# A change to a kernel

A Trainium2 kernel in raw Bass. Each change is traced through the code before it is run; then its result is given, and at the end why.

## The inputs

From the reference program:

~~~python
D_MODEL = 1024
BATCH = 1
SEQ = 256
DEPTH = 2
RET_HEADS = 4
RET_DK = 128
RET_DV = 128
FOX_HEADS = 8
FOX_DH = 64
D_FF = 2816
CHUNK = 128
Q_BLOCK = 128
ROPE_BASE = 10000.0
EPS = 1e-6
RET_QK = RET_HEADS * RET_DK
RET_V = RET_HEADS * RET_DV
FOX_W = FOX_HEADS * FOX_DH
IN_SPLITS = (RET_QK, RET_QK, RET_V, RET_V, FOX_W, FOX_W, FOX_W, FOX_HEADS, D_MODEL, D_MODEL)
IN_COLS = sum(IN_SPLITS)
GRID_W = 64
CTX_LEN = 256
HEAD_DIM = 64
A_Q_HEADS = 16
A_KV_HEADS = 4
A_GROUP = A_Q_HEADS // A_KV_HEADS
WINDOW = 128
BLOCK = 128
B_HEADS = D_MODEL // (2 * HEAD_DIM)
N_EXPERTS = 16
N_GROUPS = 4
GROUP_SIZE = N_EXPERTS // N_GROUPS
TOP_K = 2
GROUP_SCORE_K = 2
D_EXPERT = D_MODEL // 2
ROPE_THETA = 10000.0
N_A_LAYERS = (DEPTH + 1) // 2
N_B_LAYERS = DEPTH // 2
DEEPNORM_ALPHA = (2 * DEPTH) ** 0.25
DEEPNORM_BETA = (8 * DEPTH) ** -0.25
LN_EPS = 1e-6
SUBLN_EPS = 1e-5
NEG_INF = -1e30
ATTN_SCALE = HEAD_DIM ** -0.5
F32 = jnp.float32
_drawn_inputs = setup_inputs
def setup_inputs(seed=0):
    out = dict(first_inputs(seed))
    for name, value in second_inputs(seed + 1).items():
        if name != "x":
            out[name + "_2"] = value
    return out
def setup_inputs(seed=0):
    import zlib
    import numpy as np
    out = dict(_drawn_inputs(seed))
    spreads = {}
    factors = {'norm_ffn1': 3.225,
     'ret_norm': 16.758,
     'norm_ffn2': 3.668,
     'b_ada_2': 3.131,
     'sink_a_2': 56.348,
     'lambda_b_2': 6.026,
     'subln_b_2': 124.097,
     'b_forget': 3.361,
     'norm_final': 3.169}
    for name, (base, spread) in spreads.items():
        noise = np.random.default_rng([zlib.crc32(name.encode()), seed]).standard_normal(out[name].shape)
        drawn = base * np.exp(spread * noise) if base else spread * noise
        out[name] = __import__('jax').numpy.asarray(drawn.astype(out[name].dtype))
    for name, factor in factors.items():
        out[name] = (out[name] * factor).astype(out[name].dtype)
    return out
~~~

## The kernel

This version passes the check below. Parts that the changes do not touch are left out, as marked.

~~~python
from contextlib import ExitStack
import numpy as np
import concourse.bass as bass
from concourse import mybir
P = 128
D = 1024
FF = 2816
NE = 16
DE = 512
ALU = mybir.AluOpType
ACT = mybir.ActivationFunctionType
F32 = mybir.dt.float32
# ... lines 13 to 17 left out
ALPHA = 4.0 ** 0.25
# ... lines 19 to 59 left out
        self.handle, self.known, self.n, self.seen = handle, known, 0, {}
    def up(self, event=None, by=1):
        self.n += by
        if event is not None:
            self.also(event)
        return self.handle, by
    def also(self, event):
        assert event not in self.seen, event
        self.seen[event] = self.n
    def at(self, event):
        return self.handle, (1 if self.known is None else self.known[event])
    def last(self):
        return self.handle, self.n
# ... lines 73 to 75 left out
    def wait_ge(self, handle, value):
        if self.met.get(id(handle), 0) < value:
            self.met[id(handle)] = value
            self.e.wait_ge(handle, value)
# ... lines 80 to 86 left out
SUB = 1024
NSPLIT = 5
# ... lines 89 to 95 left out
def build(nc, A, out, consts, decay, known):
    with ExitStack() as ctx:
# ... lines 98 to 100 left out
        def count(name):
            counts[name] = Count(ctx.enter_context(nc.semaphore(name)), None if known is None else known[name])
            return counts[name]
# ... lines 104 to 108 left out
        XL = sb("XL", [P, 2, D])
        XC = sb("XC", [P, 2, D])
        HB = sb("HB", [P, 2, D])
        GB = sb("GB", [P, 2, D])
        SC = sb("SC", [P, 13700])
        CN = sb("CN", [P, sum(w for _, w in CONSTS)])
        SM = sb("SM", [P, 1340])
        CNT = sb("CNT", [P, 24], U32)
# ... lines 117 to 119 left out
        PS = [ctx.enter_context(nc.psum_tensor(f"PS{i}", [P, 512], F32)) for i in range(8)]
        HD = nc.dram_tensor("HD", [512, D], F32, kind="Internal").ap()
        MOD = nc.dram_tensor("MOD", [2, 2, 6144], F32, kind="Internal").ap()
        YD = nc.dram_tensor("YD", [NE * 512, D], F32, kind="Internal").ap()
        pe, act, dve, pool = (count(n) for n in ("pe_done", "act_done", "dve_done", "pool_done"))
        hi_done, lo_done = count("weight_hi_done"), count("weight_lo_done")
        raw_in = [count(f"weight_landed{i}") for i in range(NRAW)]
        first_in, const_in, ctx_in, fill_in, end_in, out_in = (count(n) for n in (
            "first_landed", "consts_landed", "ctx_landed", "fill_landed", "last_gains_landed", "out_landed"))
        bias_in, hid_in, fold_in, g1_in, g2_in = ([count(f"{n}{i}") for i in range(2)] for n in (
            "mod_bias_landed", "hidden_rows_landed", "fold_rows_landed", "attention_gate_landed", "expert_gate_landed"))
        x_in, mod_out, gain_in, hd_out, yd_out, yd_end, xg_in, yf_in, yg_in = ([count(f"{n}{i}") for i in range(2)] for n in (
            "x_landed", "mod_stored", "gain_landed", "hd_stored", "yd_stored", "yd_last_stored", "xg_landed",
            "first_results_landed", "second_results_landed"))
        more_pe, more_act, more_dve, more_gate, more_up, more_xg, more_yd = (count(f"more_{n}") for n in (
            "pe_done", "act_done", "dve_done", "gate_landed", "up_landed", "xg_landed", "yd_stored"))
        more_down = [count(f"more_down_landed{i}") for i in range(2)]
        C, at = {}, 0
# ... lines 138 to 140 left out
        ident = C["ident"]
# ... lines 142 to 173 left out
        def half_of(t, v):
            return t[:, 512 * v:512 * v + 512]
        bank = {}
        freed = [[] for _ in range(8)]
        chunks, parts, of = [], [], {}
# ... lines 179 to 181 left out
        def plan(name, w, k0, nk, c0, ncol, gain, whole=False):
            n, ks, mine = len(chunks), max(1, SUB // ncol), []
# ... lines 184 to 212 left out
        def until(m):
            ends = [b for b in edge if b > m]
            end = min(turn_of(m) + NSPLIT, turn_of(ends[0]) if ends else len(splits))
# ... lines 216 to 223 left out
        def chunk_cuts(m):
            n, k, nk = parts[m]
            w, k0, _, _, ncol, gain = chunks[n]
# ... lines 227 to 235 left out
        def hi_parts(e, q, m, most=NSPLIT):
            for _ in range(min(most, until(m) - split_hi[0])):
                i = split_hi[0]
                j = splits[i]
                split_hi[0] += 1
                n = parts[j][0]
                q.wait_ge(raw_in[n % NRAW].handle, 16 * (n // NRAW + 1))
                if i >= NSPLIT:
                    q.wait_ge(*pe.at(f"used {splits[i - NSPLIT]}"))
                for c, g in chunk_cuts(j):
                    e.activation(HI[:, i % NSPLIT, c], raw_of(j)[:, c], ACT.Copy,
                                 scale=1.0 if g is None else g).then_inc(*hi_done.up())
                hi_done.also(j)
        def lo_parts(e, q, m, most=NSPLIT):
            for _ in range(min(most, until_low(m) - split_lo[0])):
                i = split_lo[0]
                j = splits[i]
                split_lo[0] += 1
                q.wait_ge(*hi_done.at(j))
                for c, g in chunk_cuts(j):
                    hi = HI[:, i % NSPLIT, c].bitcast(F32)
                    if g is None:
                        e.tensor_tensor(LO[:, i % NSPLIT, c], raw_of(j)[:, c], hi, ALU.subtract).then_inc(*lo_done.up())
                    else:
                        e.scalar_tensor_tensor(LO[:, i % NSPLIT, c], raw_of(j)[:, c], g, hi, ALU.mult,
                                               ALU.subtract).then_inc(*lo_done.up())
                lo_done.also(j)
        def load_chunks(e, q, m, end=None):
# ... lines 264 to 290 left out
        def pe_free(q, b):
            for c, event in freed[b]:
                q.wait_ge(*c.at(event))
        def pe_gemm(e, q, name, w, k0, nk, c0, ncol, xh, xl, tiles, banks, first, last, gain=None):
            for m in plan(name, w, k0, nk, c0, ncol, gain):
# ... lines 296 to 298 left out
                for i, t in enumerate(tiles):
# ... lines 300 to 303 left out
                    for j in range(kk):
                        h, ll = tile(xh, t)[:, k + j, :], tile(xl, t)[:, k + j, :]
                        end = last and k + j == nk - 1
# ... lines 307 to 314 left out
        def pe_proj(e, q, name, w, c0, ncol, xh, xl, tiles, banks, gain=None):
# ... lines 316 to 320 left out
        def pe_by_tile(e, q, name, w, c0, xh, xl, tiles, banks, ready, gain=None):
            mine = of.get(name) or [m for k0 in (0, 4) for m in plan(name, w, k0, 4, c0, 512, gain)]
# ... lines 323 to 356 left out
        def every(src, n, at=0):
# ... lines 358 to 376 left out
        def spread_rows(row):
            return row.partition_broadcast(P).rearrange("p a n -> p (a n)")
# ... lines 379 to 495 left out
        def pe_ffn_out(e, q, s, w_out, j):
# ... lines 497 to 503 left out
            for k0 in range(0, pc // P, 2):
                for m in plan(f"{s} out {j}", w_out, c0 // P + k0, 2, 0, D, None):
# ... lines 506 to 508 left out
                    first = j == 0 and k == 0
# ... lines 510 to 521 left out
        def pe_ffn_end(e, q, s, w_out, c0, gh, gl):
            mine = plan(f"{s} out 5", w_out, c0 // P, 2, 0, D, None)
# ... lines 524 to 1303 left out
        def dve_fold_step(e, q, s, which, step, G, B, T):
            if step == 0:
                q.wait_ge(*fold_in[which].at(f"{s} fold rows {which}"))
                q.wait_ge(*gain_in[0].at(f"b {s}"))
                q.wait_ge(*gain_in[1].at(f"g {s}"))
                if which:
                    q.wait_ge(*dve.at(f"{s} fold 0"))
                e.scalar_tensor_tensor(T, G, 1.0, GB[:, 0, :], ALU.add, ALU.mult).then_inc(*dve.up(f"{s} scaled {which}"))
            if step == 1:
                q.wait_ge(*dve.at(f"{s} scaled {which}"))
                e.tensor_tensor(B, B, T, ALU.add).then_inc(*dve.up())
            if step == 2:
                e.scalar_tensor_tensor(G, G, 1.0, GB[:, 1, :], ALU.add, ALU.mult).then_inc(*dve.up(f"{s} fold {which}"))
# ... lines 1317 to 1322 left out
        def dve_add_half(e, q, s, g, h, u, src, gate):
            xs = half_of(stream(g), h)
            e.tensor_tensor(u, src, half_of(gate, h), ALU.mult).then_inc(*dve.up(f"{s} gated {g}{h}"))
            q.wait_ge(*dve.last())
            e.scalar_tensor_tensor(xs, xs, ALPHA, u, ALU.mult, ALU.add).then_inc(*dve.up(f"{s} added {g}{h}"))
            q.wait_ge(*dve.last())
            e.bn_stats(stat[:, 16 * g + 6 * h:16 * g + 6 * h + 6], xs).then_inc(*dve.up())
# ... lines 1330 to 1368 left out
        HBS = [HB[:, 0, :], HB[:, 1, :]]
# ... lines 1370 to 1385 left out
        def pe_attn_a(e, q):
# ... lines 1387 to 1417 left out
            for i in range(n + 5):
                if i == 16:
                    rot3 = Banks([0, 1, 2, 3, 4])
                if i < n:
# ... lines 1422 to 1425 left out
                    for v, u in enumerate(pair):
                        qq, kk = a_q4[64 * v:64 * v + 64, m, t * P:t * P + P], a_k4[64 * v:64 * v + 64, m // 2, :]
                        B = PS[bank[f"{s} qk {u}"]]
# ... lines 1429 to 1656 left out
        def dve_attn_out(e, q, l):
            s, tiles = f"o{l}", O_TILES[l]
            def gate(t, h):
# ... lines 1660 to 1662 left out
            def fold(which):
# ... lines 1664 to 1717 left out
        x_g0, x_g1, x_y0, x_y1, x_f0, x_f1, x_f2, x_f3, x_s2 = carve(*[1024] * 8, 64, at=2048, limit=10628)
        x_g, x_y, x_fold = [x_g0, x_g1], [x_y0, x_y1], [(x_f0, x_f2), (SC[:, 10628:11652], SC[:, 11652:12676])]
        x_fold_t = SC[:, 12676:13700]
# ... lines 1721 to 1727 stand in the diff
        def by_result(x):
            return x.rearrange("p (k t) -> p k t", k=2)[:, :, 0:2]
        x_row = [x_y1[:, P * i:P * i + P] for i in range(8)]
        x_sel = x_f3[:, 512:592]
        x_tid = [x_f3[:, 64 * i:64 * i + 64] for i in range(8)]
# ... lines 1733 to 1736 left out
        X_TILES = [4, 2]
# ... lines 1738 to 1749 left out
        def dve_places(e, q, l):
            s, NT, w = f"m{l}", X_TILES[l], 16 * X_COLS[l]
            row, col, sl = (x.rearrange("p (k t) -> p k t", k=2)[:, :, 0:NT] for x in (x_gs[:, 0:8], x_gsel[:, 0:8], x_s2[:, 4:12]))
# ... lines 1753 to 1760 left out
            row, col = (x.rearrange("p (k t) -> p k t", k=2) for x in (x_gs[:, 0:8], x_gsel[:, 0:8]))
# ... lines 1762 to 1779 left out
        def dve_list(e, q, l):
# ... lines 1781 to 1808 left out
            q.wait_ge(*dve.last())
            e.tensor_tensor(CNT[:, 8:16], step[:, 0:8], step[:, 8:16], ALU.subtract).then_inc(*dve.up())
# ... lines 1811 to 1819 stand in the diff
                if i + 1 < MORE[l]:
                    further(e, q, l, mine, one, i=i + 1, last=last)
                elif last:
                    last(i + 1)
                if end:
                    end()
            with e.Else():
                q.met = dict(met)
# ... lines 1828 to 1846 stand in the diff
                if l == 0:
                    for t, h in each:
                        if t:
                            if h == 0:
# ... lines 1851 to 1856 stand in the diff
                else:
                    for t, h in each:
                        x = pe_add_late(e, q, l, 1, t, h, False, last)
                        if last:
                            x.then_inc(pe.handle, 1)
                return x
            def more(i, last):
# ... lines 1864 to 1870 stand in the diff
                    x = e.matmul(PS[4 + 2 * t + h][:, :], hot, y, start=False, stop=last)
                    if last:
                        x.then_inc(pe.handle, 1)
                return x
            def close(i):
                if i == 0:
                    late(True)
                elif l:
                    more(i - 1, True)
                else:
# ... lines 1881 to 1888 stand in the diff
            def turn_hot(i, s, b, c0):
                if l and i == 0:
                    q.wait_ge(*dve.at(f"{s} hot"))
                else:
                    q.wait_ge(*more_dve.at(f"{s} hot"))
                for t in range(2):
                    x = e.matmul(PS[b][:, c0 + P * t:c0 + P * t + P], x_hot_more[:, P * t:P * t + P], ident, start=True,
                                 stop=True, is_transpose=True)
                x.then_inc(*more_pe.up(f"{s} hot T"))
            def one(i, s, prev):
                q.wait_ge(*more_xg.at(f"{s} x"))
                if prev and l == 0:
                    q.wait_ge(*more_dve.at(f"{prev} gated"))
                    q.wait_ge(*more_act.at(f"{prev} y in"))
                for k, b in enumerate(every(x_g[0], 8) + every(x_g[0], 8, 4)):
# ... lines 1904 to 1909 stand in the diff
                (whole if l == 0 else strips)(i, s, prev)
                if l == 0:
                    turn_hot(i, s, 3, 0)
                    q.wait_ge(*more_dve.at(f"{s} hot in"))
                    more(i, False).then_inc(*more_pe.up(f"{s} sum"))
            def whole(i, s, prev):
                for v, landed in enumerate((more_gate, more_up)):
# ... lines 1917 to 1932 left out
            def strips(i, s, prev):
# ... lines 1934 to 1944 left out
                for j in range(2):
                    x = e.matmul(PS[2][:, P * j:P * j + P], x_p[0][:, P * j:P * j + P], ident, start=True, stop=True,
                                 is_transpose=True)
                x.then_inc(*more_pe.up(f"{s} pT"))
                q.wait_ge(*more_dve.at(f"{s} pT in"))
                q.wait_ge(*more_down[down_set(l, i)].at(f"{s} w"))
                for k in range(4):
                    c = P * (k % 2) + 64 * (k // 2)
                    for h in range(2):
                        x = e.matmul(PS[3][64 * h:64 * h + 64, :], x_p[1][:, c:c + 64], half_of(more_w(l, i)[k], h),
# ... lines 1955 to 1961 stand in the diff
            more_pe.also(f"m{l} all")
            q.wait_ge(*more_act.at(f"m{l} all"))
        def act_further(e, q, l):
            def first():
                q.wait_ge(*dve.at(f"m{l} p 14"))
                if l == 0:
                    q.wait_ge(*yd_end[0].at(f"m{l} y 14"))
                    q.wait_ge(*fill_in.at("all"))
                    q.wait_ge(*more_pe.at("m0 late"))
                else:
                    q.wait_ge(*pe.at("m1 late 11"))
            def one(i, s, prev):
# ... lines 1974 to 1986 left out
                row = e.value_load(CNT[0:1, 16 + i:17 + i], min_val=NE * P, max_val=(X_TILES[l] * NE - 1) * P)
# ... lines 1988 to 1992 left out
        def dve_hot_more(e, q, l, i, c):
            s, wide = f"m{l} more {i}", X_WIDE[l]
            row, mine = by_result(x_gs[:, 0:8]), x_mw.rearrange("p (k t) -> p k t", k=2)
# ... lines 1996 to 1998 left out
            e.tensor_tensor(mine, mine, by_result(x_s2[:, 12:20]), ALU.mult).then_inc(*c.up())
            q.wait_ge(*c.last())
            slot = C["iota"][:, P - wide:P].unsqueeze(1).to_broadcast([P, P // wide, wide])
            for t in range(2):
                hot, tmp = (x.rearrange("p (a c) -> p a c", c=wide) for x in (x_hot_more[:, P * t:P * t + P], x_hot_tmp))
                e.tensor_scalar(hot, slot, row[:, 0, t:t + 1], mine[:, 0, t:t + 1], ALU.is_equal, ALU.mult).then_inc(*c.up())
                e.tensor_scalar(tmp, slot, row[:, 1, t:t + 1], mine[:, 1, t:t + 1], ALU.is_equal, ALU.mult).then_inc(*c.up())
                q.wait_ge(*c.last())
# ... lines 2007 to 2013 stand in the diff
                    q.wait_ge(*more_pe.at("m0 late"))
                else:
                    q.wait_ge(*pe.at("m1 late 11"))
                    q.wait_ge(*yd_out[0].at("m1 y 12"))
            def one(i, s, prev):
                w, wide = DE // (1 + l), X_WIDE[l]
                if l == 0:
                    if prev:
                        q.wait_ge(*more_pe.at(f"{prev} sum"))
                    dve_hot_more(e, q, l, i, more_dve)
                    q.wait_ge(*more_pe.at(f"{s} xT"))
                else:
                    q.wait_ge(*more_pe.at(f"{s} hot T"))
                    e.tensor_copy(x_hot[:, 256 * (i % 2):256 * (i % 2) + 256], PS[2][:, 256:512]).then_inc(
                        *more_dve.up(f"{s} hot in"))
                for h in range(2):
                    e.tensor_copy(x_g[1][:, 4 * wide * h:4 * wide * h + 4 * wide].rearrange("p (k t) -> p k t", k=4),
                                  PS[h][:, :].rearrange("p (k t) -> p k t", k=4)[:, :, P - wide:P]).then_inc(*more_dve.up())
# ... lines 2032 to 2037 stand in the diff
                q.wait_ge(*more_pe.at(f"{s} pT"))
                e.tensor_copy(x_p[1][:, 0:w], PS[2][:, 0:w]).then_inc(*more_dve.up(f"{s} pT in"))
                if l == 0:
                    q.wait_ge(*more_pe.at(f"{s} hot T"))
                    e.tensor_copy(x_hot_more, PS[3][:, 0:256]).then_inc(*more_dve.up(f"{s} hot in"))
                q.wait_ge(*more_pe.at(f"{s} y"))
                for h in range(2):
                    if l == 0:
                        q.wait_ge(*more_act.at(f"{s} y in"))
                        e.tensor_tensor(half_of(x_g[1], h), half_of(x_y[0], h), half_of(HBS[0], h), ALU.mult).then_inc(*more_dve.up())
                    else:
                        at_ = slice(64 * h, 64 * h + 64)
                        e.tensor_tensor(x_y[0][at_, 0:512], PS[3][at_, :], HBS[0][at_, 512 * h:512 * h + 512], ALU.mult).then_inc(
# ... lines 2051 to 2057 stand in the diff
                if l == 0:
                    q.wait_ge(*dve.at("m0 z 0"))
            def one(i, s, prev):
                if prev:
                    q.wait_ge(*more_pe.at(f"{prev} xT"))
                e.indirect_dma_start(out=x_g[0], out_offset=None, in_=HD[:, :],
                                     in_offset=bass.IndirectOffsetOnAxis(ap=IDX[:, 72 + i:73 + i], axis=0),
                                     bounds_check=511, oob_is_err=False).then_inc(*more_xg.up(f"{s} x", by=16))
# ... lines 2066 to 2068 left out
        def sp_further(e, q, l):
            n = parts[edge[l] - 1][0]
            def one(i, s, prev):
                k, side_, last = e.value_load(CNT[0:1, 8 + i:9 + i], min_val=0, max_val=NE - 1), down_set(l, i), i - 1 - l
                def down():
                    if l == 0:
                        q.wait_ge(*more_pe.at(f"{s} ab 0"))
                    else:
                        q.wait_ge(*act.at("m1 hot in"))
# ... lines 2078 to 2084 stand in the diff
                            ("e (p k) c -> p (e k) c", "e (k p) c -> p (e k) c")[l], p=P)[:, h, :]).then_inc(
                                *more_down[side_].up(by=16))
                    more_down[side_].also(f"{s} w")
                if l and i == 0:
                    down()
                for v, (w, landed) in enumerate((("w_gate_2", more_gate), ("w_up_2", more_up))):
                    if prev:
                        q.wait_ge(*more_pe.at(f"{prev} y" if l == 0 else f"{prev} ab {v}"))
# ... lines 2093 to 2101 left out
            def end():
# ... lines 2103 to 2130 left out
        def pe_moe(e, q, l, rot):
# ... lines 2132 to 2179 left out
            def gather_T(i):
                q.wait_ge(*xg_in[i % 2].at(f"{s} x {i}"))
                for g in range(2):
                    b = pe_turn(e, q, f"{s} xT {i}{g}", every(x_g[i % 2], 8, 4 * g), rot)
# ... lines 2184 to 2187 left out
            pe_places(e, q, l, rot)
            for _ in fill:
                pass
# ... lines 2191 to 2196 stand in the diff
                freed[b] = [(dve, f"{s} pT {i} lo")]
# ... lines 2198 to 2204 stand in the diff
                if i < NE:
                    xh, xl = x_T[i % 2]
                    q.wait_ge(*dve.at(f"{s} xT {i}1 lo"))
# ... lines 2208 to 2211 left out
                    if i == NE - 1:
                        rot = Banks([0, 1, 2, 3])
                if i + 1 < NE:
                    gather_T(i + 1)
# ... lines 2216 to 2221 stand in the diff
                        elif i == NE and l == 0:
                            q.wait_ge(*act.at(f"{s} hot in"))
                            for h in range(2):
                                pe_free(q, 4 + h)
                                pe_add_late(e, q, l, 0, 0, h, True, False)
                    pe_down(e, q, f"{s} y {i - 1}", ("w_down_2", l, i - 1), *x_pT[(i - 1) % 2], yb, between)
                    for h in range(2):
                        freed[yb[h]] = [(dve, f"{s} gated {i - 1}{h}") if l and i - 1 in LATE else (act, f"{s} y in {i - 1}{h}")]
            pe.also(f"{s} done")
            edge.append(len(parts))
            if l == 1:
                q.wait_ge(*act.at(f"{s} hot in"))
                for t in range(2):
# ... lines 2235 to 2241 stand in the diff
                for g in range(2):
                    q.wait_ge(*xg_in[g].at(f"m0 x {14 + g}"))
                q.wait_ge(*more_xg.at("m0 all"))
            for t in range(NT):
                q.wait_ge(*dve.at(f"{s} hid {t}"))
                e.dma_start(HD[t * P:t * P + P, :], HBS[t % 2]).then_inc(*hd_out[t % 2].up(f"{s} hid {t}", by=16))
# ... lines 2248 to 2274 left out
                next(fill, None)
            gather_hi(0)
            for i in range(NE + 1):
# ... lines 2278 to 2284 stand in the diff
                    for w in range(2):
                        act_fold_rows(e, q, s, 1, (1, 0), w, *x_fold[w])
                if 0 < i < NE:
                    weighed_hi(i - 1)
                if i < NE:
                    for m in of[f"{s} a {i}"]:
                        hi_parts(e, q, m)
# ... lines 2292 to 2295 left out
                    for m in of[f"{s} b {i}"]:
                        hi_parts(e, q, m)
                if i + 1 < NE:
                    gather_hi(i + 1)
                if i:
                    y = x_y[(i - 1) % 2]
                    for k, m in enumerate(of[f"{s} y {i - 1}"]):
                        if i == NE - 1 and k == 2:
# ... lines 2304 to 2311 stand in the diff
                            q.wait_ge(*dve.at(f"{s} gated {i - 1}{h}"))
                        if i > 2:
                            q.wait_ge(*yd_out[(i - 1) % 2].at(f"{s} y {i - 3}"))
                        e.activation(half_of(y, h), PS[bank[f"{s} y {i - 1}{h}"]][:, :], ACT.Copy).then_inc(
                            *act.up(f"{s} y in {i - 1}{h}"))
                    if l == 0 and i > NE - 2:
# ... lines 2318 to 2331 stand in the diff
            q.wait_ge(*yg_in[t].at(f"m{l} y {t}"))
            e.scalar_tensor_tensor(ya, yb, x_ew[:, 2 + t:3 + t], ya, ALU.mult, ALU.add).then_inc(*dve.up(f"m{l} summed {t}"))
        def dve_gate_early(e, q, l, t):
            ya = x_early[l][t][0]
            q.wait_ge(*g2_in[0].at(f"m{l} gate 0"))
            q.wait_ge(*dve.at(f"m{l} summed {t}"))
            e.tensor_tensor(ya, ya, HBS[0], ALU.mult).then_inc(*dve.up(f"m{l} early {t}"))
        def dve_add_early(e, q, l, t):
            x = XL[:, t, :]
            q.wait_ge(*dve.at(f"m{l} early {t}"))
            e.scalar_tensor_tensor(x, x, ALPHA, x_early[l][t][0], ALU.mult, ALU.add).then_inc(*dve.up(f"m{l} z {t}"))
        def dve_gate_late(e, q, l, n):
# ... lines 2344 to 2362 stand in the diff
        def act_add_up(e, q, l, t):
            s, ya = f"m{l}", x_pair[t % 2][0]
            q.wait_ge(*yf_in[t % 2].at(f"{s} y {t}"))
            q.wait_ge(*dve.at(f"{s} weights"))
            e.activation(ya, ya, ACT.Copy, scale=x_s2[:, 12 + t:13 + t]).then_inc(*act.up(f"{s} first {t}"))
        def act_add_second(e, q, t):
            yb = x_pair[t % 2][1]
            q.wait_ge(*yg_in[t % 2].at(f"m0 y {t}"))
            e.activation(yb, yb, ACT.Copy, scale=x_s2[:, 16 + t:17 + t]).then_inc(*act.up(f"m0 second {t}"))
        def pool_add_ctx(e, q, t):
            q.wait_ge(*act.at(f"m0 second {t}"))
            q.wait_ge(*g2_in[1].at("m0 gate 1"))
            for h in range(2):
                ya, yb = (half_of(y, h) for y in x_pair[t % 2])
# ... lines 2377 to 2411 left out
        def dve_route(e, q, l):
            s, NT = f"m{l}", X_TILES[l]
            N16 = 16 * NT
            sg, bb, ing, _, wgt, slot, t0, t1, t2 = (z[:, 0:N16] for z in x_z)
# ... lines 2416 to 2481 left out
        def dve_weights(e, q, l):
            s, NT = f"m{l}", X_TILES[l]
            wgt, slot, t1, t2 = (x_z[i][:, 0:16 * NT] for i in (4, 5, 7, 8))
# ... lines 2485 to 2495 left out
        def dve_late_weights(e, q, l):
# ... lines 2497 to 2505 left out
            col, slot, ww, early = (by_result(x) for x in (x_gsel[:, 0:8], x_s2[:, 4:12], x_s2[:, 12:20], x_ew))
# ... lines 2507 to 2515 left out
        def dve_hot(e, q, l, n, t):
            s, row = f"m{l}", by_result(x_gs[:, 0:8])
            hot, share = x_hot_T[:, 256 * n + P * t:256 * n + P * t + P], by_result(x_lw[n])
            q.wait_ge(*dve.last())
            e.tensor_scalar(hot, C["iota"], row[:, 0, t:t + 1], share[:, 0, t:t + 1], ALU.is_equal, ALU.mult).then_inc(*dve.up())
            e.tensor_scalar(x_hot_tmp, C["iota"], row[:, 1, t:t + 1], share[:, 1, t:t + 1], ALU.is_equal,
                            ALU.mult).then_inc(*dve.up())
            q.wait_ge(*dve.last())
            e.tensor_tensor(hot, hot, x_hot_tmp, ALU.add).then_inc(*dve.up(f"{s} hot" if n and t else None))
        def dve_norm_step(e, q, s, gain, g, k):
            x = stream(g)
            q.wait_ge(*gain_in[1].at(f"g {gain}"))
            q.wait_ge(*gain_in[0].at(f"b {gain}"))
            q.wait_ge(*pool.at(f"{s} rstd {g}"))
            q.wait_ge(*dve.last())
            if k == 0:
                e.scalar_tensor_tensor(x, x, mv(g, 0), GB[:, 1, :], ALU.subtract, ALU.mult).then_inc(*dve.up())
            else:
                e.scalar_tensor_tensor(x, x, mv(g, 1), GB[:, 0, :], ALU.mult, ALU.add).then_inc(*dve.up(f"{s} x {g}"))
        def dve_rows(e, q, l):
            s, none = f"m{l}", x_z[7][:, 0:NE]
            q.wait_ge(*dve.last())
            e.tensor_scalar(none, PS[bank[f"{s} tokens"]][:, 0:NE], -0.5, BIG, ALU.is_ge, ALU.mult).then_inc(*dve.up())
            q.wait_ge(*dve.last())
            e.tensor_tensor(ROW[:, :], none, C["row"], ALU.add).then_inc(*dve.up(f"{s} rows"))
        def dve_moe(e, q, l):
# ... lines 2542 to 2552 left out
            if l == 1:
                q.wait_ge(*pe.at("qb hT 00"))
                q.wait_ge(*act.at("m0 first 0"))
                q.wait_ge(*pool.at("m0 rstd 0"))
                q.wait_ge(*gain_in[1].at("g o1"))
            dve_list(e, q, l)
            for _ in dve_ada(e, q, s, X_FILL[l], x_stage):
# ... lines 2560 to 2579 stand in the diff
                if i < NE:
                    for m in of[f"{s} a {i}"] + of[f"{s} b {i}"]:
                        lo_parts(e, q, m)
# ... lines 2583 to 2588 left out
                if i + 1 < NE:
                    gather_lo(i + 1)
                if i:
                    for k, m in enumerate(of[f"{s} y {i - 1}"]):
                        if i == NE - 1 and k == 2:
                            dve_lo(e, q, f"{s} pT {i}", x_pT[i % 2][1], x_pT[i % 2][0])
# ... lines 2595 to 2629 stand in the diff
                        dve_add_late(e, q, 1, t, h)
                    dve_stats(e, q, s, t)
                dve_norms(e, q, s, s, (0, 1))
# ... lines 2633 to 2683 left out
        def sp_attn_gains(e, q, l, name):
            sp_gain(e, q, f"g {name}", A["ln_attn_g_2"][l:l + 1, :], 1)
            sp_gain(e, q, f"b {name}", A["ln_attn_b_2"][l:l + 1, :], 0)
        def sp_moe(e, q, l):
# ... lines 2688 to 2690 left out
            if l == 0:
                q.wait_ge(*dve.at("o0 fold 1"))
                sp_ffn_gains(e, q, l, "m0")
            sp_ada(e, q, s, X_FILL[l])
            for i in range(NE + 1):
                if i < NE:
                    for m in of[f"{s} a {i}"] + of[f"{s} b {i}"]:
                        load_chunks(e, q, m)
# ... lines 2699 to 2711 stand in the diff
        b_turn = [b_p1, b_p0]
        b_q4 = b_q.rearrange("p (n t) -> p n t", n=8)
        b_k4 = b_k.rearrange("p (n t) -> p n t", n=8)
# ... lines 2715 to 2848 left out
        def dve_modulate_b(e, q, t):
            G, B = x_fold[0]
# ... lines 2851 to 2855 left out
        def dve_attn_b(e, q):
# ... lines 2857 to 2896 left out
            for i in range(n + 6):
# ... lines 2898 to 2902 left out
                if 0 <= i - 1 < n:
                    u = i - 1
                    s0, s1, ra = b_ss[:, 2 * u:2 * u + 1], b_ss[:, 2 * u + 1:2 * u + 2], b_ra[:, u:u + 1]
                    p0, p1 = (half_of(b_p[u % 3], m) for m in range(2))
# ... lines 2907 to 3088 left out
~~~

## The check

Each version is built for the chip and then run in the instruction-level simulator with its race detector on. The run must end, and the outputs must be finite and agree with the reference within bounds. A version can fail by a data race, a semaphore race, a deadlock, NaN or inf, wrong values, a read of memory that it has not written, or a refusal by the build. The simulator fills memory that was never written with NaN and refuses most reads of bytes that still belong to an earlier tile. The race detector takes semaphore waits and drains, with what follows from them, as order. Queue order serves between TensorE's matmuls and transposes, except in the row-tile case below; on another engine it does not order a compute instruction's write after an earlier compute instruction's read, whatever the distance. It also counts as data races, when nothing orders them, two engines on one PSUM bank and 32-partition quadrant, reads included; two matmuls from different row tiles of one tiling mode into one bank and quadrant; and two Pool instructions in which different Q7 cores both read or both write the same 16 partitions, the cores being counted from each operand's start partition. A wait on an engine's compute instruction covers its earlier compute instructions. Most reads of SBUF or PSUM bytes last written under another tensor's name are refused, padding included.

## Change 1, to the kernel above

~~~diff
--- before.py
+++ after.py
@@ -1721,7 +1721,7 @@
         x_s, x_p = ([half_of(f, b) for b in range(2)] for f in (x_f1, x_f3))
         x_pair = [(x_g0, x_g1), (x_y0, x_y1)]
         x_early = [[(x_g0, x_g1), (x_fold_t, SC[:, 0:1024])], [(XC[:, 0, :], XC[:, 1, :]), (x_f0, x_f2)]]
-        x_gated = [[x_f1, x_f3], [x_early[1][0][1], x_early[1][1][1]]]
+        x_gated = [x_f1, x_f3]
         x_hot_T, x_hot_tmp, x_hot, x_hot_more = SC[:, 512:1024], SC[:, 1184:1312], SC[:, 1536:2048], SC[:, 10304:10560]
         x_ew, x_lw, x_lcol, x_mw = x_s2[:, 20:24], [x_s2[:, 24:28], x_s2[:, 28:32]], x_s2[:, 48:56], x_s2[:, 56:60]
         LATE = (NE - 2, NE - 1)
@@ -1811,9 +1811,11 @@
             e.reduce_sum(col, same, AX).then_inc(*dve.up())
             q.wait_ge(*dve.last())
             e.tensor_scalar(IDX[:, 72:80], col, EMPTY, None, ALU.add).then_inc(*dve.up(f"{s} list"))
-        def further(e, q, l, mine, one, first=None, end=None, i=0, last=None):
+        def further(e, q, l, mine, one, first=None, end=None, i=0, last=None, count=None):
             n0, met = [c.n for c in mine], dict(q.met)
-            with e.If(e.value_load(CNT[0:1, i:i + 1], min_val=0, max_val=64) > 0):
+            if count is None:
+                count = e.value_load(CNT[0:1, i:i + 1], min_val=0, max_val=64)
+            with e.If(count > 0):
                 if first:
                     first()
                 one(i, f"m{l} more {i}", f"m{l} more {i - 1}" if i else None)
@@ -1828,19 +1830,23 @@
                 for c, n in zip(mine, n0):
                     if n:
                         e.wait_ge(c.handle, n)
-                if last:
-                    last(i)
+                made = last(i) if last else 0
                 for c, n in zip(mine, n0):
                     if c is more_xg:
                         e.inc_swdge_sem([c.handle], [c.n - n], mode="add")
-                    elif c.n > n:
-                        e.sem_inc(c.handle, c.n - n)
+                    elif c.n > n + made:
+                        e.sem_inc(c.handle, c.n - n - made)
             q.met = met
         def pe_add_late(e, q, l, n, t, h, start, last):
-            q.wait_ge(*dve.at(f"m{l} gated {LATE[n]}{h}"))
+            if l == 0 and t:
+                q.wait_ge(*act.at(f"m0 y in {LATE[n]}{h}"))
+                y = half_of(x_y[n], h)
+            else:
+                q.wait_ge(*dve.at(f"m{l} gated {LATE[n]}{h}"))
+                y = half_of(x_gated[n], h)
             return e.matmul(PS[4 + 2 * t + h][:, :], x_hot[:, 256 * n + P * t:256 * n + P * t + P],
-                            half_of(x_gated[l][n], h), start=start, stop=last)
-        def pe_further(e, q, l):
+                            y, start=start, stop=last)
+        def pe_further(e, q, l, count):
             each = [(t, h) for t in range(2) for h in range(2)]
             none = MK[0:1, 1:129]
             def late(last):
@@ -1851,6 +1857,9 @@
                                 for g in range(2):
                                     pe_free(q, 6 + g)
                             pe_add_late(e, q, l, 0, t, h, True, False)
+                            for k in range(2):
+                                q.wait_ge(*act.at(f"m0 {('first', 'second')[k]} 1"))
+                                e.matmul(PS[6 + h][:, :], ident, half_of(x_early[0][1][k], h), start=False, stop=False)
                         x = pe_add_late(e, q, l, 1, t, h, False, last)
                         if last:
                             x.then_inc(pe.handle, 1)
@@ -1864,7 +1873,7 @@
                 q.wait_ge(*more_dve.at(f"m{l} more {i} gated"))
                 for t, h in each:
                     if l == 0:
-                        hot, y = x_hot_more[:, P * t:P * t + P], half_of(x_g[1], h)
+                        hot, y = x_hot_more[:, P * t:P * t + P], half_of(x_y[0] if t else x_g[1], h)
                     else:
                         hot = x_hot[64 * h:64 * h + 64, 256 * (i % 2) + P * t:256 * (i % 2) + P * t + P]
                         y = x_y[0][64 * h:64 * h + 64, 0:512]
@@ -1881,8 +1890,9 @@
                     for t, h in each:
                         e.matmul(PS[4 + 2 * t + h][:, :], none, none.unsqueeze(1).to_broadcast([1, 4, P]), start=False,
                                  stop=True).then_inc(pe.handle, 1)
+                return 0
             def first():
-                for b in range(4):
+                for b in range(2):
                     pe_free(q, b)
                 if l == 0:
                     late(False).then_inc(*more_pe.up("m0 late"))
@@ -1904,6 +1914,9 @@
                     x = e.matmul(PS[k // 4][:, P * (k % 4):P * (k % 4) + P], b, ident, start=True, stop=True,
                                  is_transpose=True)
                 x.then_inc(*more_pe.up(f"{s} xT"))
+                if i == 0:
+                    for b in (2, 3):
+                        pe_free(q, b)
                 if l:
                     turn_hot(i, s, 2, 256)
                 q.wait_ge(*more_dve.at(f"{s} xT in"))
@@ -1955,7 +1968,7 @@
                                      start=k == 0, stop=k == 3)
                 x.then_inc(*more_pe.up(f"{s} y"))
             q.wait_ge(*dve.at(f"m{l} list"))
-            further(e, q, l, [more_pe], one, first, last=close)
+            further(e, q, l, [more_pe], one, first, last=close, count=count)
             for t, h in each:
                 pe.up(f"m{l} sum {t}{h}")
                 freed[4 + 2 * t + h] = [(dve, f"m{l} added {t}{h}")]
@@ -2007,7 +2020,29 @@
                 e.tensor_tensor(hot, hot, tmp, ALU.add).then_inc(*c.up())
                 q.wait_ge(*c.last())
             c.also(f"{s} hot")
+        def dve_second_early(e, q, up, done):
+            ya, yb = x_early[1][1]
+            x = XL[:, 1, :]
+            q.wait_ge(*act.at("m1 first 1"))
+            q.wait_ge(*yg_in[1].at("m1 y 1"))
+            q.wait_ge(*g2_in[0].at("m1 gate 0"))
+            q.wait_ge(*dve.at("o1 x 1"))
+            e.scalar_tensor_tensor(ya, yb, x_ew[:, 3:4], ya, ALU.mult, ALU.add).then_inc(*up(None))
+            q.wait_ge(*done())
+            e.tensor_tensor(ya, ya, HBS[0], ALU.mult).then_inc(*up(None))
+            q.wait_ge(*done())
+            e.scalar_tensor_tensor(x, x, ALPHA, ya, ALU.mult, ALU.add).then_inc(*up("m1 z 1"))
         def dve_further(e, q, l):
+            n0 = more_dve.n
+            def alone(i):
+                if l == 0 or i:
+                    return 0
+                made = [0]
+                def up(event):
+                    made[0] += 1
+                    return more_dve.handle, 1
+                dve_second_early(e, q, up, lambda: (more_dve.handle, n0 + made[0]))
+                return made[0]
             def first():
                 q.wait_ge(*pe.at(f"m{l} done"))
                 if l == 0:
@@ -2032,6 +2067,8 @@
                 more_dve.also(f"{s} xT in")
                 if l and i + 1 < MORE[l]:
                     dve_hot_more(e, q, l, i + 1, more_dve)
+                if l and i == 0:
+                    dve_second_early(e, q, more_dve.up, more_dve.last)
                 q.wait_ge(*more_pe.at(f"{s} ab 1"))
                 q.wait_ge(*more_act.at(f"{s} silu"))
                 e.tensor_tensor(x_p[0][:, 0:w], x_s[0][:, 0:w], PS[3][:, 0:w], ALU.mult).then_inc(*more_dve.up(f"{s} p"))
@@ -2051,7 +2088,7 @@
                             *more_dve.up())
                 more_dve.also(f"{s} gated")
             q.wait_ge(*dve.at(f"m{l} list"))
-            further(e, q, l, [more_dve], one, first)
+            further(e, q, l, [more_dve], one, first, last=alone)
         def pool_further(e, q, l):
             def first():
                 q.wait_ge(*pe.at(f"m{l} xT 141"))
@@ -2078,7 +2115,7 @@
                     if last >= 0:
                         q.wait_ge(*more_pe.at(f"m{l} more {last} y"))
                     if side_:
-                        q.wait_ge(*dve.at("m1 z 1"))
+                        q.wait_ge(*more_dve.at("m1 z 1"))
                         q.wait_ge(*more_pe.at("m1 more 0 sum"))
                     for h in range(4):
                         e.dma_start(more_w(l, i)[h], A["w_down_2"][l, bass.ds(k, 1)].rearrange(
@@ -2191,6 +2228,8 @@
             pe_spin(e, q, SPIN[l][2], rot)
             rot = Banks(list(range(8)))
             gather_T(0)
+            q.wait_ge(*dve.at(f"{s} list"))
+            count = e.value_load(CNT[0:1, 0:1], min_val=0, max_val=64)
             def weighed_T(i):
                 q.wait_ge(*dve.at(f"{s} p {i}"))
                 b = pe_turn(e, q, f"{s} pT {i}", every(x_p[i % 2], 4), rot)
@@ -2198,7 +2237,7 @@
             for i in range(NE + 1):
                 if 0 < i < NE:
                     weighed_T(i - 1)
-                if i == 7:
+                if i == 12:
                     q.wait_ge(*dve.at(f"{s} hot"))
                     b = pe_turn(e, q, f"{s} hot T", blocks(x_hot_T), rot)
                     freed[b] = [(act, f"{s} hot in")]
@@ -2216,6 +2255,8 @@
                 if i:
                     q.wait_ge(*dve.at(f"{s} pT {i - 1} lo"))
                     yb = [pe_bank(q, f"{s} y {i - 1}{h}", rot) for h in range(2)]
+                    if i == NE:
+                        yb = bank[f"{s} y {i - 1}0"], bank[f"{s} y {i - 1}1"] = [3, 2]
                     def between():
                         if i == NE - 1:
                             weighed_T(NE - 1)
@@ -2235,7 +2276,7 @@
                     for h in range(2):
                         pe_free(q, 4 + 2 * t + h)
                         pe_add_late(e, q, l, 0, t, h, True, False).then_inc(*pe.up(f"{s} late {t}{h}"))
-            pe_further(e, q, l)
+            pe_further(e, q, l, count)
         def act_moe(e, q, l):
             s, NT = f"m{l}", X_TILES[l]
             if l == 1:
@@ -2278,7 +2319,10 @@
                 if i == 1:
                     for _ in fill:
                         pass
-                if i == 7:
+                if l == 0 and i == 10:
+                    q.wait_ge(*dve.at("m0 fold 1"))
+                    sp_attn_gains(e, q, 0, "o0 again")
+                if i == 12:
                     q.wait_ge(*pe.at(f"{s} hot T"))
                     e.activation(x_hot, PS[bank[f"{s} hot T"]][:, :], ACT.Copy).then_inc(*act.up(f"{s} hot in"))
                 if l == 0 and i == 3:
@@ -2304,8 +2348,10 @@
                             weighed_hi(NE - 1)
                         hi_parts(e, q, m)
                     if i == NE:
-                        for t in range(2):
-                            act_add_early(e, q, l, t)
+                        act_add_early(e, q, l, 0, 1)
+                        act_add_early(e, q, l, 1, 2 - l)
+                        if l == 0:
+                            hi_parts(e, q, of["qb p0"][0], 2)
                     for h in range(0 if l and i - 1 in LATE else 2):
                         q.wait_ge(*pe.at(f"{s} y {i - 1}{h} 0"))
                         if i == NE:
@@ -2318,14 +2364,21 @@
                         q.wait_ge(*act.at(f"{s} y in {i - 1}1"))
                         e.dma_start(YD[(i - 1) * P:i * P, :], y).then_inc(
                             *yd_end[(i - 1) % 2].up(f"{s} y {i - 1}", by=16))
+            if l == 1:
+                q.wait_ge(*dve.at("o1 x 0"))
+                q.wait_ge(*dve.at("o1 x 1"))
+                for row, slot in ((A["ln_ffn_g_2"], 1), (A["ln_ffn_b_2"], 0)):
+                    e.dma_start(GB[:, slot, :], spread_rows(row[1:2, :])).then_inc(*end_in.up("gains" if slot == 0 else None, by=16))
             act_further(e, q, l)
             if l == 0:
                 hi_parts(e, q, of["qb p0"][0])
-        def act_add_early(e, q, l, t):
-            y = x_early[l][t][0]
+        def act_add_early(e, q, l, t, n):
             q.wait_ge(*dve.at(f"m{l} early weights"))
-            q.wait_ge(*yf_in[t].at(f"m{l} y {t}"))
-            e.activation(y, y, ACT.Copy, scale=x_ew[:, t:t + 1]).then_inc(*act.up(f"m{l} first {t}"))
+            for k in range(n):
+                y = x_early[l][t][k]
+                q.wait_ge(*(yg_in if k else yf_in)[t].at(f"m{l} y {t}"))
+                e.activation(y, y, ACT.Copy, scale=x_ew[:, 2 * k + t:2 * k + t + 1]).then_inc(
+                    *act.up(f"m{l} {('first', 'second')[k]} {t}"))
         def dve_sum_early(e, q, l, t):
             ya, yb = x_early[l][t]
             q.wait_ge(*act.at(f"m{l} first {t}"))
@@ -2344,19 +2397,20 @@
             s = f"m{l}"
             for h in range(2):
                 q.wait_ge(*g2_in[0].at(f"{s} gate 0"))
-                if l:
-                    q.wait_ge(*dve.at(f"{s} summed {n}"))
                 if l == 0 and n == 0:
                     q.wait_ge(*act.at(f"{s} y in {LATE[n]}{h}"))
                 else:
                     q.wait_ge(*pe.at(f"{s} y {LATE[n]}{h} 0"))
                 y = half_of(x_y[n], h) if l == 0 and n == 0 else PS[bank[f"{s} y {LATE[n]}{h}"]][:, :]
-                e.tensor_tensor(half_of(x_gated[l][n], h), y, half_of(HBS[0], h),
+                e.tensor_tensor(half_of(x_gated[n], h), y, half_of(HBS[0], h),
                                 ALU.mult).then_inc(*dve.up(f"{s} gated {LATE[n]}{h}"))
         def dve_add_late(e, q, l, t, h):
             s, xs = f"m{l}", half_of(XL[:, t, :], h)
             q.wait_ge(*pe.at(f"{s} sum {t}{h}"))
-            q.wait_ge(*dve.at(f"{s} z {t}"))
+            if l and t:
+                q.wait_ge(*more_dve.at("m1 z 1"))
+            else:
+                q.wait_ge(*dve.at(f"{s} z {t}"))
             e.tensor_tensor(xs, xs, PS[4 + 2 * t + h][:, :], ALU.add).then_inc(*dve.up(f"{s} added {t}{h}"))
             q.wait_ge(*dve.last())
             e.bn_stats(stat[:, 16 * t + 6 * h:16 * t + 6 * h + 6], xs).then_inc(*dve.up())
@@ -2560,20 +2614,19 @@
                 pass
             gather_lo(0)
             for i in range(NE + 1):
-                if i == 2:
+                if i == 1:
                     dve_late_weights(e, q, l)
-                if 3 <= i < 7:
-                    dve_hot(e, q, l, (i - 3) // 2, (i - 3) % 2)
+                for n, at_ in enumerate((2, 3, 10, 11)):
+                    if i == at_:
+                        dve_hot(e, q, l, n // 2, n % 2)
                 if l == 0 and i == 4:
                     q.wait_ge(*mod_out[0].at("mod 10"))
-                if l == 0 and 4 <= i < 7:
-                    for k in (2 * i - 8, 2 * i - 7):
-                        dve_fold_step(e, q, s, k // 3, k % 3, *x_fold[k // 3], x_fold_t)
-                if l == 0 and 8 <= i < NE:
-                    dve_norm_step(e, q, "o0", "o0 again", (i - 8) // 2, i % 2)
-                if l == 1 and 7 <= i < 11:
-                    dve_norm_step(e, q, "o1", "o1", (i - 7) // 2, (i - 7) % 2)
-                if l == 1 and i == 11:
+                if l == 0 and 4 <= i < 10:
+                    dve_fold_step(e, q, s, (i - 4) // 3, (i - 4) % 3, *x_fold[(i - 4) // 3], x_fold_t)
+                for n, at_ in enumerate((11, 12, 13, 14, 14, 15)):
+                    if l == 0 and i == at_:
+                        dve_norm_step(e, q, "o0", "o0 again", 1 + n // 2, n % 2)
+                if l == 1 and i == 8:
                     dve_hot_more(e, q, l, 0, dve)
                 if 0 < i < NE:
                     dve_lo(e, q, f"{s} pT {i - 1}", x_pT[(i - 1) % 2][1], x_pT[(i - 1) % 2][0])
@@ -2595,35 +2648,38 @@
                         lo_parts(e, q, m)
             if l == 0:
                 dve_gate_late(e, q, 0, 0)
+                for k in range(2):
+                    dve_norm_step(e, q, "o0", "o0 again", 0, k)
                 dve_sum_early(e, q, 0, 0)
                 dve_gate_early(e, q, 0, 0)
                 dve_gate_late(e, q, 0, 1)
                 dve_add_early(e, q, 0, 0)
                 dve_further(e, q, 0)
+                lo_parts(e, q, of["qb p0"][0], 1)
                 for h in range(2):
                     dve_add_late(e, q, 0, 0, h)
                 dve_stats(e, q, s, 0)
-                dve_sum_early(e, q, 0, 1)
+                lo_parts(e, q, of["qb p0"][0], 1)
                 q.wait_ge(*pe.at("m0 sum 11"))
                 dve_modulate_b(e, q, 0)
-                dve_gate_early(e, q, 0, 1)
-                lo_parts(e, q, of["qb p0"][0], 1)
+                dve_add_half(e, q, s, 1, 0, half_of(x_early[0][1][0], 0), PS[6][:, :], HBS[0])
                 dve_hidden_lo(e, q, "qb", 0)
-                dve_add_early(e, q, 0, 1)
-                for h in range(2):
-                    dve_add_late(e, q, 0, 1, h)
+                dve_add_half(e, q, s, 1, 1, half_of(x_early[0][1][0], 1), PS[7][:, :], HBS[0])
                 dve_stats(e, q, s, 1)
                 lo_parts(e, q, of["qb p0"][0], 1)
                 dve_modulate_b(e, q, 1)
                 lo_parts(e, q, of["qb p0"][0])
                 dve_hidden_lo(e, q, "qb", 1)
             else:
-                for t in range(2):
-                    dve_sum_early(e, q, 1, t)
-                    dve_gate_late(e, q, 1, t)
-                for t in range(2):
-                    dve_gate_early(e, q, 1, t)
-                    dve_add_early(e, q, 1, t)
+                dve_gate_late(e, q, 1, 0)
+                for k in range(2):
+                    dve_norm_step(e, q, "o1", "o1", 0, k)
+                dve_sum_early(e, q, 1, 0)
+                dve_gate_early(e, q, 1, 0)
+                dve_gate_late(e, q, 1, 1)
+                dve_add_early(e, q, 1, 0)
+                for k in range(2):
+                    dve_norm_step(e, q, "o1", "o1", 1, k)
                 dve_further(e, q, 1)
                 for t in range(2):
                     for h in range(2):
@@ -2699,13 +2755,6 @@
                 if i:
                     for m in of[f"{s} y {i - 1}"]:
                         load_chunks(e, q, m)
-                if l == 0 and i == 7:
-                    q.wait_ge(*dve.at("m0 fold 1"))
-                    sp_attn_gains(e, q, 0, "o0 again")
-            if l == 1:
-                q.wait_ge(*dve.at("o1 x 1"))
-                for row, slot in ((A["ln_ffn_g_2"], 1), (A["ln_ffn_b_2"], 0)):
-                    e.dma_start(GB[:, slot, :], spread_rows(row[1:2, :])).then_inc(*end_in.up("gains" if slot == 0 else None, by=16))
             sp_further(e, q, l)
         b_q, b_k, b_tok2, b_p0, b_p1, b_pt0, b_pt1 = carve(2048, 4096, 1024, 1024, 1024, 512, 512, limit=10240)
         b_p, b_pt, b_tok = [b_p0, b_p1, b_tok2], [b_pt0, b_pt1], [b_tok2[:, 0:512], b_tok2[:, 512:1024], b_pt0, b_pt1]
~~~

### Trace

1. The hunks in order.
- `x_gated` becomes `[x_f1, x_f3]` for both layers; before, layer 1 used XC[:,1,:] and x_f2.
- `further` takes `count`, and `last` returns `made`, which lowers the Else `sem_inc`.
- `pe_add_late` reads `x_y[n]` for layer 0, t=1.
- Layer 0 `late` adds identity matmuls into banks 6 and 7.
- `more` uses `x_y[0]` for t=1.
- `first` frees banks 0 and 1; `one` frees 2 and 3 after xT.
- `dve_second_early` is new and increments `more_dve`.
- SP waits `more_dve` "m1 z 1".
- PE loads `count` early, after "list".
- The hot turn moves from trip 7 to 12.
- The last `yb` becomes [3, 2].
- ACT issues the "o0 again" gains (`gain_in`) at i=10 and the last gains (`end_in`). Both leave SP.
- `act_add_early` gains `n`.
- DVE steps are re-timed; the layer 0 t=1 sum goes through `dve_add_half`.

2. Do the last `yb` banks have an owner? `rot = Banks([0, 1, 2, 3])` starts in trip 15. If it hands out banks in list order, y 14 takes 0 and 1, pT 15 takes 2, and trip 16 asks for 3 and 0, then overrides to 3 and 2. Bank 2 holds pT 15, freed by `(dve, "pT 15 lo")`, and `q.wait_ge(*dve.at(f"{s} pT {i - 1} lo"))` stands just before. What frees bank 0 is "gated 14 0" or "y in 14 0", neither of which needs y 15. `yb = a, b = [3, 2]` leaves `yb` a list.

3. Do banks 2 and 3 stay guarded in `further`? xT writes `PS[k // 4]` for k 0 to 7, which is banks 0 and 1 only. The pe_free of 2 and 3 follows before `turn_hot(i, s, 2, 256)`. In layer 0, `late` waits for the gating and act events. The guard is moved, not lost.

4. Is the Else branch sound for DVE in layer 1? With n0 before it, three increments of one each follow, with waits at n0+1 and n0+2, and then `sem_inc` adds c.n - n - 3. The Trainium skill's PSUM page says a sequencer instruction waits only for dispatch, so this `sem_inc` may precede the third completion. The reader is `dve_add_late` for t=1, which waits `more_dve` "m1 z 1". Before it, t=0 issues "added 00" and waits `dve.last()`. A wait on a later DVE instruction covers the earlier ones, so z 1 has finished. Other printed `more_dve` waits of this layer sit in untaken branches. The branch holds.

5. `close` ends with `return 0`, and `alone` returns 0 for layer 0 or i>0, so the arithmetic `n + made` has integers. PE `count` is loaded after `dve` "list", which DVE produces before its expert loop, so no cycle appears there.

6. Is x_f1 free when layer 1 writes gated 14? `x_s` halves are read by DVE for p 15. `dve_gate_late(1, 0)` waits for y 14, and y 14 contains `weighed_T(NE - 1)`, which waits `dve` "p 15". For gated 15, y 15 follows the pT 15 reads of x_f3. Both writes are ordered.

7. Is x_f3 free when layer 1 `one` writes `x_p[0]`, its first half? That half now also holds gated 15, read by PE in `late`. DVE waits only for "ab 1" and the silu. Whether `late` precedes "ab 1" is in the left-out body of `strips`, so a possible race stays undecided.

8. Who increments `gain_in` now? `dve_fold_step` waits `gain_in[0].at("b m0")` and `gain_in[1].at("g m0")`, whose loads remain in `sp_moe` through `sp_ffn_gains(e, q, l, "m0")`. `sp_attn_gains(e, q, 0, "o0 again")` now runs in `act_moe`. `dve_norm_step` waits for those events on the same two counters. The body of `sp_gain` is left out, but the event names fix the counters.

9. How is a value assigned? `up` does `self.n += by`, then `self.seen[event] = self.n`. A value is therefore the cumulative total in the order in which Python builds the calls, not the run order. Before, all the printed gains came from SP, where these orders agree. Other stores keep issuers apart: ACT stores y 14 and y 15 of layer 0 on `yd_end`, separate from `yd_out`.

10. Is building done phase by phase, which could keep the order? `act_moe` for layer 0 uses `of["qb p0"][0]`, a plan of the following phase, and `until` uses `edge` and `len(splits)`. PE is thus planned beyond this phase before ACT is built. The two-pass `known` table also fits engine programs built whole. The final driver is left out, so this is strong evidence rather than certainty.

11. Case ACT before SP, with ACT's 16 counted first. "b m0" then has a value that includes ACT's 16. DVE's fold step waits for it; ACT issues its 16 only after `q.wait_ge(*dve.at("m0 fold 1"))`, which is behind that fold step. SP alone falls 16 short, unless a later SP gain fills in, and the printed later gains are for o1. This is a cycle.

12. Case SP before ACT. "b o0 again" then includes every later SP gain, o1 among them. `dve_norm_step` waits for that total within layer 0, while the o1 gains come from a later part of SP's program, after layer 0 work that DVE must finish. That is a cycle too. Only a phase-by-phase ACT/SP build, with SP first in the phase, would avoid both.

13. Is `end_in` hit likewise? Both increments move together to ACT, after waits on "o1 x 0" and "o1 x 1". DVE makes those before `dve_further(e, q, 1)`, so its total of 32 is unaffected in the printed lines.

14. Remaining places. `act_add_early` uses columns `2 * k + t`, matching the old `2 + t` for the second result. Layer 1 uses n=1, so "m1 first 1" exists. The identity matmuls accumulate after a `start=True` matmul in the same bank, with waits on "first 1" and "second 1".

15. Weighing. The counter with two issuing engines comes first: with engines built whole, either order leaves DVE waiting in layer 0 for increments behind its own progress. The x_f3 overlap is only possible and comes later. The forecast is a deadlock, with the unseen driver order as the main doubt.

Verdict before the run: it deadlocks (chance of passing: 32 in 100).

### Result

The version deadlocked.

~~~text
DeadlockException: Deadlock detected!
simulate(): machine quiescent with 44 timeline(s) still parked — deadlock:
  core 0 I-14937: parked on SemWait { wait: SyncWait { sync_type: semaphore, id: 102, ant_name: Some("dve_done"), wait_mode: sem_ge_imm, wait_value: Some(352), wait_reg: None }, receive_overhead_ns: 4 }
  core 0 I-19106: parked on SemWait { wait: SyncWait { sync_type: semaphore, id: 130, ant_name: Some("gain_landed0"), wait_mode: sem_ge_imm, wait_value: Some(32), wait_reg: None }, receive_overhead_ns: 11 }
  core 0 I-22306: parked on SemWait { wait: SyncWait { sync_type: semaphore, id: 102, ant_name: Some("dve_done"), wait_mode: sem_ge_imm, wait_value: Some(356), wait_reg: None }, receive_overhead_ns: 35 }
  core 0 I-23477: parked on SemWait { wait: SyncWait { sync_type: semaphore, id: 105, ant_name: Some("weight_lo_done"), wait_mode: sem_ge_imm, wait_value: Some(700), wait_reg: None }, receive_overhead_ns: 0 }
  core 0 I-6400: parked on SemWait { wait: SyncWait { sync_type: semaphore, id: 102, ant_name: Some("dve_done"), wait_mode: sem_ge_imm, wait_value: Some(352), wait_reg: None }, receive_overhead_ns: 29 }
[cut]
~~~

## Trying a fix

Step 11 found the mechanism of this cycle. The parked wait on gain_landed0 for 32 fits ACT's "b o0 again" counted as the first 16, while SP has landed only 16. The repair gives ACT's loads their own counter, keeping the moved issue. The message is cut.

~~~diff
--- before.py
+++ after.py
@@ -135,4 +135,5 @@
             "pe_done", "act_done", "dve_done", "gate_landed", "up_landed", "xg_landed", "yd_stored"))
         more_down = [count(f"more_down_landed{i}") for i in range(2)]
+        again_in = count("gains_again_landed")
         C, at = {}, 0
         for n, w in CONSTS:
@@ -2322,5 +2323,7 @@
                 if l == 0 and i == 10:
                     q.wait_ge(*dve.at("m0 fold 1"))
-                    sp_attn_gains(e, q, 0, "o0 again")
+                    for row, slot in ((A["ln_attn_g_2"], 1), (A["ln_attn_b_2"], 0)):
+                        e.dma_start(GB[:, slot, :], spread_rows(row[0:1, :])).then_inc(
+                            *again_in.up("o0 again" if slot == 0 else None, by=16))
                 if i == 12:
                     q.wait_ge(*pe.at(f"{s} hot T"))
@@ -2579,6 +2582,9 @@
         def dve_norm_step(e, q, s, gain, g, k):
             x = stream(g)
-            q.wait_ge(*gain_in[1].at(f"g {gain}"))
-            q.wait_ge(*gain_in[0].at(f"b {gain}"))
+            if gain == "o0 again":
+                q.wait_ge(*again_in.at(gain))
+            else:
+                q.wait_ge(*gain_in[1].at(f"g {gain}"))
+                q.wait_ge(*gain_in[0].at(f"b {gain}"))
             q.wait_ge(*pool.at(f"{s} rstd {g}"))
             q.wait_ge(*dve.last())
~~~

Each gain counter now has one issuing engine, so every total follows that engine's order, and the wait for 32 on the new counter covers both ACT loads. One more semaphore is needed, and a left-out reader might still name "o0 again" on `gain_in`. The deadlock may have hidden a second fault: step 7's overlap on `x_f3`, or an SP gain load ordered only after an earlier norm step. A pass is somewhat more likely than not. Chance of passing: 60 in 100.

The patched version passed the check.

The pass confirms that the cycle is gone and that one more semaphore fits; it was not run on a chip. It does not show how the left-out lines order later SP gain loads or the `x_f3` uses. The patch also writes the two loads out in place of the call to `sp_attn_gains`, and the body of `sp_gain` is left out, so the printed lines do not show whether anything else in it was dropped. The patch cures the fault: both loads stay on ACT at trip 10, `dve_norm_step` still waits for both, and nothing is given up. The printed lines show no other counter in need of the same mend.

## Why change 1 failed

A wait value taken from `Count.up` is a total in build order, so it holds only if no increment counted in it can be issued solely after that wait. Before the change, SP's program order kept this for `gain_in` in the printed lines. Step 11's "b m0" is probably the later stall: `sp_moe` waits for "o0 fold 1" before it loads the "m0" gains, and "b m0" would then stand at 64. The first short wait is for "g_final", whose load is left out. A chip would hang too: the Trainium skill's hang page lists unsatisfiable semaphore waits as a cause.

The trace in hindsight. The forecast was right. Steps 8 to 11 decided it. Step 10 rested on an inference about the left-out driver. The result settles its doubt: the engines are not built in an order that keeps the counts right, and the parked wait value favours step 11 over step 12. Step 11 has the mechanism but places the stall at "b m0"; it misses that ACT's 16 would also raise the value of an earlier "g_final", which fits better. Step 6 leans on `weighed_T(NE - 1)` inside a partly omitted body. Step 7's overlap on `x_f3` stayed undecided; the patched version leaves those lines alone and passes with them, though the deciding body of `strips` is left out.

To carry over. When a change moves a DMA to another issuing engine, check whether its semaphore's wait values are totals counted in build order; if any other engine raises the same semaphore, see whether any wait value now includes an increment that is issued only after that wait.
